# A change to a kernel

A Trainium2 kernel in Tile. Each change is traced through the code before it is run; then its result is given, and at the end why.

## The inputs

From the reference program:

~~~python
D_MODEL = 2048
BATCH = 1
SEQ = 256
DEPTH = 1
GRID_W = 64
CTX_LEN = 256
D_CONV = 2048
CONV_WIDTH = 31
D_RNN = 2048
RNN_BLOCKS = 16
RNN_BW = D_RNN // RNN_BLOCKS
SHORT_CONV = 4
LRU_C = 8.0
EPS = 1e-6
SPLITS = [D_CONV, 2 * D_CONV, 3 * D_CONV, 3 * D_CONV + D_RNN, 3 * D_CONV + 2 * D_RNN,
          3 * D_CONV + 2 * D_RNN + D_MODEL]
D_IN = 3 * D_CONV + 2 * D_RNN + 2 * D_MODEL
RX0 = 3 * D_CONV
RX1 = RX0 + D_RNN
kernel_name = "hybrid_conformer_rglru_dit_block"
_drawn_inputs = setup_inputs
def setup_inputs(seed: int = 0) -> dict:
    key = jax.random.key(seed)
    ks = jax.random.split(key, 24)
    f32 = jnp.float32
    nrm = lambda k, shape, s: jax.random.normal(k, shape, f32) * s
    a0 = jax.random.uniform(ks[20], (DEPTH, 2, D_RNN), f32, 0.9, 0.999)
    s0 = a0 ** (1.0 / LRU_C)
    return {
        "x": nrm(ks[0], (BATCH, SEQ, D_MODEL), 1.0),
        "c": nrm(ks[1], (BATCH, D_MODEL), 1.0),
        "ctx": nrm(ks[2], (BATCH, CTX_LEN, D_MODEL), 1.0),
        "c_ctx": nrm(ks[3], (D_MODEL,), 1.0),
        "w_ada": nrm(ks[4], (DEPTH, D_MODEL, 3 * D_MODEL), 0.5 * D_MODEL ** -0.5),
        "b_ada": nrm(ks[5], (DEPTH, 3 * D_MODEL), 0.01),
        "norm_g": 1.0 + nrm(ks[6], (DEPTH, D_MODEL), 0.05),
        "w_in": nrm(ks[7], (DEPTH, D_MODEL, D_IN), D_MODEL ** -0.5),
        "b_in": nrm(ks[8], (DEPTH, D_IN), 0.01),
        "conv_dw": nrm(ks[9], (DEPTH, CONV_WIDTH, D_CONV), CONV_WIDTH ** -0.5),
        "conv_dw_b": nrm(ks[10], (DEPTH, D_CONV), 0.01),
        "conv_ln_g": 1.0 + nrm(ks[11], (DEPTH, D_CONV), 0.05),
        "conv_ln_b": nrm(ks[12], (DEPTH, D_CONV), 0.01),
        "w_conv_out": nrm(ks[13], (DEPTH, D_CONV, D_MODEL), D_CONV ** -0.5),
        "rnn_conv": nrm(ks[14], (DEPTH, 2, SHORT_CONV, D_RNN), SHORT_CONV ** -0.5),
        "rnn_conv_b": nrm(ks[15], (DEPTH, 2, D_RNN), 0.01),
        "rnn_w_r": nrm(ks[16], (DEPTH, 2, RNN_BLOCKS, RNN_BW, RNN_BW), RNN_BW ** -0.5),
        "rnn_b_r": nrm(ks[17], (DEPTH, 2, D_RNN), 0.01),
        "rnn_w_i": nrm(ks[18], (DEPTH, 2, RNN_BLOCKS, RNN_BW, RNN_BW), RNN_BW ** -0.5),
        "rnn_b_i": nrm(ks[19], (DEPTH, 2, D_RNN), 0.01),
        "rnn_lam": jnp.log(s0) - jnp.log1p(-s0),
        "w_rnn_out": nrm(ks[21], (DEPTH, D_RNN, D_MODEL), D_RNN ** -0.5),
        "w_o": nrm(ks[22], (DEPTH, D_MODEL, D_MODEL), D_MODEL ** -0.5),
        "final_g": 1.0 + nrm(ks[23], (D_MODEL,), 0.05),
    }
def setup_inputs(seed=0):
    import zlib
    import numpy as np
    out = dict(_drawn_inputs(seed))
    spreads = {}
    factors = {'b_ada': 4.516,
     'norm_g': 3.827,
     'b_in': 6.527,
     'conv_dw_b': 8.0,
     'conv_ln_g': 8.0,
     'conv_ln_b': 61.501,
     'rnn_conv_b': 7.09,
     'rnn_b_r': 64.0,
     'rnn_b_i': 51.813}
    for name, (base, spread) in spreads.items():
        noise = np.random.default_rng([zlib.crc32(name.encode()), seed]).standard_normal(out[name].shape)
        drawn = base * np.exp(spread * noise) if base else spread * noise
        out[name] = __import__('jax').numpy.asarray(drawn.astype(out[name].dtype))
    for name, factor in factors.items():
        out[name] = (out[name] * factor).astype(out[name].dtype)
    return out
~~~

## The kernel

This version passes the check below.

~~~python
from collections import deque
from contextlib import ExitStack
import concourse.bass as bass
import concourse.tile as tile
from concourse import mybir
from concourse._compat import with_exitstack
F32 = mybir.dt.float32
F32R = mybir.dt.float32r
AF = mybir.ActivationFunctionType
ALU = mybir.AluOpType
PSUM = bass.MemoryType.PSUM
ADD, MUL, SUB = ALU.add, ALU.mult, ALU.subtract
P = 128
KT = 16
T = 256
GW = 64
CW = 31
NEARLY = 6
XRB = 5
EPS = 1e-6
BUD_XR, BUD_ZR, BUD, BUD_LN = 10.5, 3.0, 3.0, 2.6
BA, BG, BZC, BXR, BZR, BGC, BGR = 0, 16, 32, 48, 64, 80, 96
_PCOLS = {}
_n = 0
for _name, _w in (("b_in", 112), ("b_ada", 96), ("norm_g", 32), ("dw", KT * CW), ("dwb", KT), ("lng", KT),
                  ("lnb", KT), ("rconv", 2 * 4 * KT), ("rcb", 2 * KT), ("br", 2 * KT), ("bi", 2 * KT),
                  ("lam", 2 * KT), ("fg", KT), ("sel", 2), ("cc", 2 * KT)):
    _PCOLS[_name] = (_n, _w)
    _n += _w
NPAR = _n
def block_order():
    seq = [("in", BXR + m) for m in range(NEARLY, KT)]
    seq += [("in", BZR + m) for m in range(KT)]
    seq += [("in", BGR + m) for m in range(KT)]
    for m in range(KT):
        seq += [("in", BA + m), ("in", BG + m)]
    seq += [("rnn", m) for m in range(KT)]
    seq += [("in", BZC + m) for m in range(KT)]
    seq += [("in", BGC + m) for m in range(KT)]
    seq += [("conv", m) for m in range(KT)]
    seq += [("o", m) for m in range(KT)]
    return seq
@with_exitstack
def block_kernel(ctx, tc, xcat, par, wada, wearly, wall, wgate, out):
    nc = tc.nc
    V, A, PE, SP = nc.vector, nc.scalar, nc.tensor, nc.sync
    const = ctx.enter_context(tc.tile_pool(name="const", bufs=1))
    wraw_p = ctx.enter_context(tc.tile_pool(name="wraw", bufs=4))
    whl_p = ctx.enter_context(tc.tile_pool(name="whl", bufs=4))
    ps = ctx.enter_context(tc.tile_pool(name="ps", bufs=6, space=PSUM))
    ps1 = ctx.enter_context(tc.tile_pool(name="ps1", bufs=1, space=PSUM))
    def psum(name):
        return ps.tile([P, 512], F32, tag="b", name=name)
    pt = const.tile([P, NPAR], F32, name="pt")
    SP.dma_start(out=pt, in_=par)
    def pc(name, i, n=1):
        a, w = _PCOLS[name]
        return pt[:, a + i:a + i + n]
    def pall(name):
        a, w = _PCOLS[name]
        return pt[:, a:a + w]
    ones = const.tile([P, P], F32, name="ones")
    V.memset(ones, 1.0 / 2048.0)
    epst = const.tile([P, 1], F32, name="epst")
    V.memset(epst, EPS)
    csil = const.tile([P, KT, 32], F32, name="csil")
    V.memset(csil, 0.0)
    A.activation(out=csil[:, :, 0:2], in_=pall("cc").rearrange("p (k v) -> p k v", v=2), func=AF.Silu)
    sh2 = const.tile([P, KT, 2], F32, name="sh2")
    sc2 = const.tile([P, KT, 2], F32, name="sc2")
    gth = const.tile([P, KT, 2], F32, name="gth")
    hbin = const.tile([P, 112], F32, name="hbin")
    V.tensor_scalar(out=hbin, in0=pall("b_in"), scalar1=0.5, scalar2=None, op0=MUL)
    hdw = pall("dw")
    V.tensor_scalar(out=hdw, in0=hdw, scalar1=0.5, scalar2=None, op0=MUL)
    hbr = const.tile([P, 2 * KT], F32, name="hbr")
    V.tensor_scalar(out=hbr, in0=pall("br"), scalar1=0.5, scalar2=None, op0=MUL)
    hbi = const.tile([P, 2 * KT], F32, name="hbi")
    V.tensor_scalar(out=hbi, in0=pall("bi"), scalar1=0.5, scalar2=None, op0=MUL)
    m4sp = const.tile([P, 2 * KT], F32, name="m4sp")
    p2sp = const.tile([P, 2 * KT], F32, name="p2sp")
    sp_a = const.tile([P, 2 * KT], F32, name="sp_a")
    sp_b = const.tile([P, 2 * KT], F32, name="sp_b")
    sp_c = const.tile([P, 2 * KT], F32, name="sp_c")
    lam = pall("lam")
    A.activation(out=sp_a, in_=lam, func=AF.Abs)
    A.activation(out=sp_a, in_=sp_a, func=AF.Exp, scale=-1.0)
    V.tensor_scalar(out=sp_b, in0=sp_a, scalar1=2.0, scalar2=None, op0=ADD)
    V.reciprocal(out=sp_b, in_=sp_b)
    V.tensor_tensor(out=sp_a, in0=sp_a, in1=sp_b, op=MUL)
    V.tensor_tensor(out=sp_b, in0=sp_a, in1=sp_a, op=MUL)
    V.tensor_scalar(out=sp_c, in0=sp_b, scalar1=1.0 / 17, scalar2=1.0 / 15, op0=MUL, op1=ADD)
    for d in (13, 11, 9, 7, 5, 3, 1):
        V.tensor_tensor(out=sp_c, in0=sp_c, in1=sp_b, op=MUL)
        V.tensor_scalar(out=sp_c, in0=sp_c, scalar1=1.0 / d, scalar2=None, op0=ADD)
    V.tensor_tensor(out=sp_c, in0=sp_c, in1=sp_a, op=MUL)
    V.tensor_scalar(out=sp_a, in0=lam, scalar1=-1.0, scalar2=0.0, op0=MUL, op1=ALU.max)
    V.scalar_tensor_tensor(out=sp_c, in0=sp_c, scalar=2.0, in1=sp_a, op0=MUL, op1=ADD)
    V.tensor_scalar(out=m4sp, in0=sp_c, scalar1=-4.0, scalar2=None, op0=MUL)
    V.tensor_scalar(out=p2sp, in0=sp_c, scalar1=2.0, scalar2=None, op0=MUL)
    xh = const.tile([P, KT, 2, T], F32R, name="xh")
    xl = const.tile([P, KT, 2, T], F32R, name="xl")
    hp = const.tile([P, 2 * KT, T], F32, name="hp")
    hbuf, p2 = hp[:, :KT, :], hp[:, KT:, :]
    xr_ = hp.rearrange("p (k s) t -> p k (s t)", s=2)
    def split(hi, lo, src):
        A.activation(out=hi, in_=src, func=AF.Copy)
        V.tensor_tensor(out=lo, in0=src, in1=hi.bitcast(F32), op=SUB)
    def load(src):
        raw = wraw_p.tile([P, 1024], F32, tag="raw", name="raw")
        SP.dma_start(out=raw, in_=src)
        return raw
    def wsplit(raw):
        hi = whl_p.tile([P, 1024], F32R, tag="whi", name="whi")
        lo = whl_p.tile([P, 1024], F32R, tag="wlo", name="wlo")
        split(hi, lo, raw)
        return hi, lo
    def rsqrt(dst, tmp, src):
        A.activation(out=dst, in_=src, func=AF.Sqrt, bias=epst)
        V.reciprocal(out=dst, in_=dst)
        V.tensor_tensor(out=tmp, in0=dst, in1=dst, op=MUL)
        V.scalar_tensor_tensor(out=tmp, in0=src, scalar=EPS, in1=tmp, op0=ADD, op1=MUL)
        V.tensor_scalar(out=tmp, in0=tmp, scalar1=-0.5, scalar2=1.5, op0=MUL, op1=ADD)
        V.tensor_tensor(out=dst, in0=dst, in1=tmp, op=MUL)
    def ada_mms(acc, raw, rnd):
        for i in range(2):
            k = 2 * rnd + i
            q = k % 4
            PE.matmul(out=acc[32 * q:32 * q + 32, :], lhsT=csil[:, k, :], rhs=raw[:, 512 * i:512 * i + 512],
                      start=(k < 4), stop=(k >= 12), tile_position=(0, 32 * q))
    def ada_fin(acc, row_p, g):
        row = row_p.tile([P, 512], F32, tag="row", name="row")
        V.tensor_copy(row, acc)
        tp = ps1.tile([P, 4, 2], F32, tag="tp", name="tp")
        for i in range(4):
            PE.matmul(out=tp[:, i, :], lhsT=row[:, 128 * i:128 * i + 128], rhs=pall("sel"), start=True, stop=True)
        j, grp = g % 4, g // 4
        dst = (sh2, sc2, gth)[grp][:, 4 * j:4 * j + 4, :]
        V.tensor_tensor(out=dst, in0=tp, in1=pc("b_ada", 8 * g, 8).rearrange("p (k v) -> p k v", v=2), op=ADD)
        if grp == 1:
            V.scalar_tensor_tensor(out=dst, in0=dst, scalar=1.0,
                                   in1=pc("norm_g", 8 * j, 8).rearrange("p (k v) -> p k v", v=2),
                                   op0=ADD, op1=MUL)
        if grp == 2:
            V.tensor_scalar(out=dst, in0=dst, scalar1=0.5, scalar2=None, op0=MUL)
    def mm3(acc, first, last, triples):
        n = len(triples)
        for i, (w, x) in enumerate(triples):
            PE.matmul(out=acc, lhsT=w, rhs=x, start=(first and i == 0), stop=(last and i == n - 1))
    acc0 = [psum(f"xr{m}") for m in range(NEARLY)]
    with ExitStack() as st:
        sp = st.enter_context(tc.tile_pool(name="start", bufs=1))
        ada_p = st.enter_context(tc.tile_pool(name="ada", bufs=8))
        row_p = st.enter_context(tc.tile_pool(name="row", bufs=2))
        def ada_chunk(g):
            acc = ps1.tile([P, 512], F32, tag="ada", name="ada")
            for rnd in range(8):
                raw = ada_p.tile([P, 1024], F32, tag="ada", name="adaraw")
                SP.dma_start(out=raw, in_=wada[g, rnd])
                ada_mms(acc, raw, rnd)
            ada_fin(acc, row_p, g)
        for i in range(4):
            SP.dma_start(out=xr_[:, 4 * i:4 * i + 4, :], in_=xcat[:, 4 * i:4 * i + 4, :])
        ms = ps1.tile([P, 512], F32, tag="tp", name="ms")
        for k in range(KT):
            sq = row_p.tile([P, 512], F32, tag="sq", name="sq")
            A.activation(out=sq, in_=xr_[:, k, :], func=AF.Square)
            PE.matmul(out=ms, lhsT=ones, rhs=sq, start=(k == 0), stop=(k == KT - 1))
        rinv = sp.tile([P, 512], F32, name="rinv")
        rtmp = sp.tile([P, 512], F32, name="rtmp")
        rms = sp.tile([P, 512], F32, name="rms")
        V.tensor_copy(rms, ms)
        rsqrt(rinv, rtmp, rms)
        for j in range(4):
            ada_chunk(j)
            ada_chunk(4 + j)
            wt = [load(wearly[j, i]) for i in range(NEARLY // 2)]
            for k in range(4 * j, 4 * j + 4):
                xk = xr_[:, k, :]
                V.tensor_tensor(out=xk, in0=xk, in1=rinv, op=MUL)
                for s in range(2):
                    V.tensor_scalar(out=xk[:, T * s:T * s + T], in0=xk[:, T * s:T * s + T],
                                    scalar1=sc2[:, k, 1 - s:2 - s], scalar2=sh2[:, k, 1 - s:2 - s],
                                    op0=MUL, op1=ADD)
                split(xh[:, k].rearrange("p s t -> p (s t)"), xl[:, k].rearrange("p s t -> p (s t)"), xk)
            for i in range(NEARLY // 2):
                hi, lo = wsplit(wt[i])
                for b in range(2):
                    m = 2 * i + b
                    tr3 = []
                    for kk in range(4):
                        c = 512 * b + 128 * kk
                        k = 4 * j + kk
                        tr3 += [(hi[:, c:c + 128], xh[:, k]), (hi[:, c:c + 128], xl[:, k])]
                    for kk in range(4):
                        c = 512 * b + 128 * kk
                        tr3 += [(lo[:, c:c + 128], xh[:, 4 * j + kk])]
                    mm3(acc0[m].rearrange("p (s t) -> p s t", s=2), j == 0, j == 3, tr3)
    seq = block_order()
    NS = len(seq)
    raws, parts = {}, {}
    def stage_load(s):
        if s < NS:
            raws[s] = [load(wall[s, h]) for h in range(2)]
    def stage_split(s, h):
        if s < NS:
            parts[s, h] = wsplit(raws[s][h])
    def block_mms(s, acc, movh, movl, half):
        hi, lo = parts.pop((s, half))
        tr3 = []
        for kk in range(8):
            k = 8 * half + kk
            w = hi[:, 128 * kk:128 * kk + 128]
            tr3 += [(w, movh(k)), (w, movl(k))]
        for kk in range(8):
            tr3 += [(lo[:, 128 * kk:128 * kk + 128], movh(8 * half + kk))]
        mm3(acc, half == 0, half == 1, tr3)
    both = (lambda k: xh[:, k], lambda k: xl[:, k])
    lat = (lambda k: xh[:, k, 1, :], lambda k: xl[:, k, 1, :])
    ctxp = (lambda k: xh[:, k, 0, :], lambda k: xl[:, k, 0, :])
    side = deque()
    carry = [0.0]
    def run_side(budget):
        carry[0] += budget
        while side and carry[0] > 0:
            cost, f = side.popleft()
            f()
            carry[0] -= cost
        if not side:
            carry[0] = min(carry[0], 0.0)
    ph1 = ExitStack()
    rp = ph1.enter_context(tc.tile_pool(name="rnn", bufs=2))
    XR, GW_, HU = {}, {}, {}
    emitted = [-1]
    have_h, have_z = set(), set()
    def seg(t, d):
        v = t.rearrange("p (s t) -> p s t", s=2)
        return v if d == 0 else v[:, ::-1, :]
    def tap(d, j, m):
        return pc("rconv", (d * 4 + j) * KT + m)
    def r_evac(m, acc):
        while emitted[0] < 2 * (m - XRB) + 2:
            run_side(0.5)
        xr = XR[m] = rp.tile([P, 2, T], F32, tag="xr", name="xr", bufs=XRB)
        A.activation(out=xr, in_=acc.rearrange("p (s t) -> p s t", s=2), func=AF.Identity,
                     bias=pc("b_in", BXR + m))
        for h in (2 * m, 2 * m + 1):
            r_tick(h)
        if m == KT - 1:
            for h in range(2 * KT, 2 * KT + 5):
                r_tick(h)
    def r_first(h):
        m, d = h // 2, h % 2
        xc = rp.tile([P, 512], F32, tag="xc", name="xc", bufs=5)
        HU[h] = {"xc": xc}
        A.activation(out=seg(xc, d), in_=XR[m], func=AF.Identity, scale=tap(d, 0 if d else 3, m),
                     bias=pc("rcb", d * KT + m))
        if d == 0:
            gw = GW_[m] = rp.tile([P, 512], F32, tag="gw", name="gw", bufs=1)
            SP.dma_start(out=gw, in_=wgate[m])
    def r_tap(h, j):
        m, d = h // 2, h % 2
        xr, xc = XR[m], seg(HU[h]["xc"], d)
        if d == 0:
            o, i, w = xc[:, :, j:], xr[:, :, :T - j], tap(0, 3 - j, m)
        else:
            o, i, w = xc[:, :, :T - j], xr[:, :, j:], tap(1, j, m)
        V.scalar_tensor_tensor(out=o, in0=i, scalar=w, in1=o, op0=MUL, op1=ADD)
    def r_split_hi(h):
        m, d = h // 2, h % 2
        u = HU[h]
        u["ch"] = rp.tile([P, 512], F32R, tag="ch", name="ch", bufs=2)
        u["cl"] = rp.tile([P, 512], F32R, tag="cl", name="cl", bufs=2)
        A.activation(out=u["ch"], in_=u["xc"], func=AF.Copy)
    def r_split_g(m):
        gh = rp.tile([P, 512], F32R, tag="gh", name="gh", bufs=1)
        gl = rp.tile([P, 512], F32R, tag="gl", name="gl", bufs=1)
        split(gh, gl, GW_[m])
        GW_[m] = (gh, gl)
    def r_split_lo(h):
        u = HU[h]
        V.tensor_tensor(out=u["cl"], in0=u["xc"], in1=u["ch"].bitcast(F32), op=SUB)
    def r_gates(h):
        m, d = h // 2, h % 2
        u = HU[h]
        gh, gl = GW_[m]
        ch, cl = u["ch"], u["cl"]
        u["tr"] = rp.tile([P, 512], F32, tag="tr", name="tr", bufs=4)
        u["ti"] = rp.tile([P, 512], F32, tag="ti", name="ti", bufs=3)
        u["a"] = rp.tile([P, 512], F32, tag="a", name="a", bufs=2)
        i = h % 2 * KT + m
        for q, dst, hb in ((0, u["tr"], hbr), (1, u["ti"], hbi)):
            acc = psum("gate")
            c = 128 * (2 * d + q)
            mm3(acc, True, True, [(gh[:, c:c + 128], ch), (gh[:, c:c + 128], cl), (gl[:, c:c + 128], ch)])
            A.activation(out=dst, in_=acc, func=AF.Tanh, scale=0.5, bias=hb[:, i:i + 1])
        A.activation(out=u["a"], in_=u["tr"], func=AF.Exp, scale=m4sp[:, i:i + 1], bias=m4sp[:, i:i + 1])
        A.activation(out=u["tr"], in_=u["tr"], func=AF.Tanh, scale=p2sp[:, i:i + 1], bias=p2sp[:, i:i + 1])
        if d == 1:
            for g in (h - 1, h):
                A.activation(out=HU[g]["tr"], in_=HU[g]["tr"], func=AF.Sqrt)
    def r_mul(h, i):
        u = HU[h]
        if i == 0:
            V.scalar_tensor_tensor(out=u["tr"], in0=u["a"], scalar=1.0, in1=u["tr"], op0=ADD, op1=MUL)
        elif i == 1:
            V.scalar_tensor_tensor(out=u["ti"], in0=u["ti"], scalar=1.0, in1=u["xc"], op0=ADD, op1=MUL)
        else:
            V.tensor_tensor(out=u["ti"], in0=u["ti"], in1=u["tr"], op=MUL)
    def r_scan(h):
        u = HU[h]
        r = (lambda t: t) if h % 2 == 0 else (lambda t: t[:, ::-1])
        V.tensor_tensor_scan(out=r(u["tr"]), data0=r(u["a"]), data1=r(u["ti"]), initial=0.0, op0=MUL, op1=ADD)
    def r_sum(h):
        m = h // 2
        f, b = HU.pop(h - 1)["tr"], HU.pop(h)["tr"]
        del XR[m], GW_[m]
        have_h.add(m)
        if m not in have_z:
            V.tensor_tensor(out=hbuf[:, m], in0=f[:, T:], in1=b[:, :T], op=ADD)
        else:
            hs = rp.tile([P, T], F32, tag="hs", name="hs", bufs=1)
            V.tensor_tensor(out=hs, in0=f[:, T:], in1=b[:, :T], op=ADD)
            hz_product(m, hs)
    def hz_product(m, other):
        V.scalar_tensor_tensor(out=other, in0=other, scalar=0.25, in1=hbuf[:, m], op0=MUL, op1=MUL)
        split(xh[:, m, 0, :], xl[:, m, 0, :], other)
    def r_tick(t):
        s5, s3, s2, s1 = (x if 0 <= x < 2 * KT else None for x in (t - 5, t - 3, t - 2, t - 1))
        def add(x, cost, f, *args):
            if x is not None:
                side.append((cost, lambda: f(x, *args)))
        add(s2, 0.0, r_split_hi)
        add(s5, 0.66, r_mul, 0)
        add(s1, 0.66, r_tap, 1)
        add(s5, 0.66, r_mul, 1)
        add(s1, 0.66, r_tap, 2)
        add(s5, 0.6, r_mul, 2)
        add(s1, 0.66, r_tap, 3)
        add(s5, 0.6, r_scan)
        add(s2, 0.6, r_split_lo)
        if s5 is not None and s5 % 2:
            add(s5, 1.2, r_sum)
        add(s3, 0.0, r_gates)
        if s2 is not None and s2 % 2 == 0:
            side.append((0.6, lambda: r_split_g(s2 // 2)))
        if t < 2 * KT:
            side.append((0.0, lambda: r_first(t)))
        side.append((0.0, lambda: emitted.__setitem__(0, t)))
    def evac_zr(m, acc):
        tz = rp.tile([P, T], F32, tag="tz", name="tz", bufs=2)
        zz = hbuf[:, m] if m not in have_h else rp.tile([P, T], F32, tag="hs", name="zz", bufs=1)
        A.activation(out=tz, in_=acc, func=AF.Tanh, scale=0.5, bias=hbin[:, BZR + m:BZR + m + 1])
        A.activation(out=zz, in_=acc, func=AF.Identity, bias=pc("b_in", BZR + m))
        V.scalar_tensor_tensor(out=zz, in0=tz, scalar=1.0, in1=zz, op0=ADD, op1=MUL)
        have_z.add(m)
        if m in have_h:
            hz_product(m, zz)
    def slot(s, mov, N, budget):
        acc = psum(f"acc{s}")
        view = acc[:, :N] if N == T else acc.rearrange("p (s t) -> p s t", s=2)
        stage_load(s + 2)
        for h in range(2):
            block_mms(s, view, *mov, h)
            stage_split(s + 1, h)
            run_side(budget / 2)
        return acc if N == 512 else acc[:, :N]
    s = 0
    stage_load(0)
    for h in range(2):
        stage_split(0, h)
    stage_load(1)
    for m in range(NEARLY):
        r_evac(m, acc0[m])
    for m in range(NEARLY, KT):
        r_evac(m, slot(s, both, 512, BUD_XR))
        s += 1
    for m in range(KT):
        evac_zr(m, slot(s, lat, T, BUD_ZR))
        s += 1
    for m in range(KT):
        acc = slot(s, lat, T, BUD)
        A.activation(out=p2[:, m], in_=acc, func=AF.Tanh, scale=0.5, bias=hbin[:, BGR + m:BGR + m + 1])
        s += 1
    run_side(1e9)
    ph1.close()
    ph2 = ExitStack()
    cp = ph2.enter_context(tc.tile_pool(name="conv", bufs=1))
    tp2 = ph2.enter_context(tc.tile_pool(name="ctmp", bufs=2))
    vb = hbuf
    cv = cp.tile([P, KT, T], F32, name="cv")
    zc = cp.tile([P, KT, T], F32, name="zc")
    tgc = vb
    av = {}
    def conv_ops(ms):
        ops = []
        def first(m):
            A.activation(out=cv[:, m], in_=vb[:, m], func=AF.Identity,
                         scale=hdw[:, m * CW + 15:m * CW + 16], bias=pc("dwb", m))
        def tapop(m, j):
            d = j - 15
            n = GW - abs(d)
            o0, i0 = max(0, -d), max(0, d)
            o = cv[:, m].rearrange("p (r c) -> p r c", c=GW)[:, :, o0:o0 + n]
            i = vb[:, m].rearrange("p (r c) -> p r c", c=GW)[:, :, i0:i0 + n]
            V.scalar_tensor_tensor(out=o, in0=i, scalar=hdw[:, m * CW + j:m * CW + j + 1], in1=o, op0=MUL, op1=ADD)
        for m in ms:
            ops.append((0.0, lambda m=m: first(m)))
        for j in range(CW):
            if j != 15:
                for m in ms:
                    ops.append((0.37, lambda m=m, j=j: tapop(m, j)))
        return ops
    def evac_a(m, acc):
        av[m] = tp2.tile([P, T], F32, tag="av", name="av")
        A.activation(out=av[m], in_=acc, func=AF.Identity, bias=pc("b_in", BA + m))
    def evac_g(m, acc):
        tg = tp2.tile([P, T], F32, tag="tg", name="tg")
        A.activation(out=tg, in_=acc, func=AF.Tanh, scale=0.5, bias=hbin[:, BG + m:BG + m + 1])
        V.scalar_tensor_tensor(out=vb[:, m], in0=tg, scalar=1.0, in1=av.pop(m), op0=ADD, op1=MUL)
    for m in range(KT):
        evac_a(m, slot(s, lat, T, BUD))
        s += 1
        evac_g(m, slot(s, lat, T, BUD))
        if m % 2:
            side.extend(conv_ops((m - 1, m)))
        s += 1
    for m in range(KT):
        acc = slot(s, ctxp, T, BUD)
        V.scalar_tensor_tensor(out=p2[:, m], in0=p2[:, m], scalar=1.0, in1=acc, op0=ADD, op1=MUL)
        s += 1
    for m in range(KT):
        acc = slot(s, lat, T, BUD)
        A.activation(out=zc[:, m], in_=acc, func=AF.Silu, bias=pc("b_in", BZC + m))
        s += 1
    run_side(1e9)
    rstd = tp2.tile([P, T], F32, tag="rstd", name="rstd", bufs=1)
    mean = tp2.tile([P, T], F32, tag="mean", name="mean", bufs=1)
    var = tp2.tile([P, T], F32, tag="var", name="var", bufs=1)
    mps = ps1.tile([P, T], F32, tag="tp", name="mps")
    for m in range(KT):
        PE.matmul(out=mps, lhsT=ones, rhs=cv[:, m], start=(m == 0), stop=(m == KT - 1))
    V.tensor_copy(mean, mps)
    vps = ps1.tile([P, T], F32, tag="tp", name="vps")
    def ln_center(m):
        V.tensor_tensor(out=cv[:, m], in0=cv[:, m], in1=mean, op=SUB)
        sq = tp2.tile([P, T], F32, tag="sq", name="sq")
        A.activation(out=sq, in_=cv[:, m], func=AF.Square)
        PE.matmul(out=vps, lhsT=ones, rhs=sq, start=(m == 0), stop=(m == KT - 1))
    def ln_rstd():
        V.tensor_copy(var, vps)
        rsqrt(rstd, mean, var)
    def ln_a(m):
        V.tensor_tensor(out=cv[:, m], in0=cv[:, m], in1=rstd, op=MUL)
        A.activation(out=cv[:, m], in_=cv[:, m], func=AF.Silu, scale=pc("lng", m), bias=pc("lnb", m))
    def ln_b(m):
        V.tensor_tensor(out=cv[:, m], in0=cv[:, m], in1=zc[:, m], op=MUL)
        split(xh[:, m, 0, :], xl[:, m, 0, :], cv[:, m])
    for m in range(KT):
        side.append((0.4, lambda m=m: ln_center(m)))
    side.append((5.0, ln_rstd))
    for m in range(KT + 1):
        if m < KT:
            side.append((0.4, lambda m=m: ln_a(m)))
        if m:
            side.append((0.8, lambda m=m: ln_b(m - 1)))
    for m in range(KT):
        acc = slot(s, lat, T, BUD_LN)
        A.activation(out=tgc[:, m], in_=acc, func=AF.Tanh, scale=0.5, bias=hbin[:, BGC + m:BGC + m + 1])
        s += 1
    run_side(1e9)
    def gt_chunk(g):
        acc = ps1.tile([P, 512], F32, tag="ada", name="ada")
        for rnd in range(8):
            ada_mms(acc, load(wada[g, rnd]), rnd)
        ada_fin(acc, tp2, g)
    for m in range(KT):
        acc = slot(s, ctxp, T, 0.0)
        V.scalar_tensor_tensor(out=tgc[:, m], in0=tgc[:, m], scalar=1.0, in1=acc, op0=ADD, op1=MUL)
        V.tensor_tensor(out=p2[:, m], in0=p2[:, m], in1=tgc[:, m], op=ADD)
        split(xh[:, m, 1, :], xl[:, m, 1, :], p2[:, m])
        if m % 4 == 1:
            gt_chunk(8 + m // 4)
        s += 1
    fps = ps1.tile([P, T], F32, tag="tp", name="fps")
    for m in range(KT):
        xt = tp2.tile([P, T], F32, tag="xt", name="xt")
        SP.dma_start(out=xt, in_=xcat[:, m, T:])
        acc = slot(s, lat, T, 0.0)
        V.scalar_tensor_tensor(out=vb[:, m], in0=acc, scalar=gth[:, m, 0:1], in1=xt, op0=MUL, op1=ADD)
        sq = tp2.tile([P, T], F32, tag="sq", name="sq")
        A.activation(out=sq, in_=vb[:, m], func=AF.Square)
        PE.matmul(out=fps, lhsT=ones, rhs=sq, start=(m == 0), stop=(m == KT - 1))
        A.activation(out=vb[:, m], in_=vb[:, m], func=AF.Copy, scale=pc("fg", m))
        s += 1
    V.tensor_copy(var, fps)
    rsqrt(rstd, mean, var)
    for i in range(4):
        o = vb[:, 4 * i:4 * i + 4]
        V.tensor_tensor(out=o, in0=o, in1=rstd.unsqueeze(1).to_broadcast([P, 4, T]), op=MUL)
        SP.dma_start(out=out[:, 4 * i:4 * i + 4, :], in_=o)
    ph2.close()
def _pack(i):
    import numpy as np
    def cols(a):
        a = np.asarray(a)
        return np.moveaxis(a.reshape(a.shape[:-1] + (-1, P)), -1, 0)
    sel = np.zeros((P, 2), np.float32)
    for q in range(4):
        for v in range(2):
            sel[32 * q + v, v] = 1.0
    two = lambda a: np.repeat(cols(a)[:, :, None], 2, axis=2)
    cc = np.stack([cols(i["c"][0]), cols(i["c_ctx"])], axis=2)
    parts = {
        "b_in": cols(i["b_in"][0]), "b_ada": two(i["b_ada"][0]), "norm_g": two(i["norm_g"][0]),
        "dw": np.moveaxis(cols(i["conv_dw"][0]), 1, 2), "dwb": cols(i["conv_dw_b"][0]),
        "lng": cols(i["conv_ln_g"][0]), "lnb": cols(i["conv_ln_b"][0]),
        "rconv": cols(i["rnn_conv"][0]), "rcb": cols(i["rnn_conv_b"][0]), "br": cols(i["rnn_b_r"][0]),
        "bi": cols(i["rnn_b_i"][0]), "lam": cols(i["rnn_lam"][0]), "fg": cols(i["final_g"]),
        "sel": sel, "cc": cc,
    }
    par = np.concatenate([parts[n].reshape(P, -1) for n in _PCOLS], axis=1)
    xcat = np.concatenate([cols(i["ctx"][0]).transpose(0, 2, 1), cols(i["x"][0]).transpose(0, 2, 1)], axis=2)
    wada = i["w_ada"][0].reshape(8, 2, P, 12, 512).transpose(3, 0, 2, 1, 4).reshape(12, 8, P, 1024)
    def tiles(w):
        return w.reshape(KT, P, -1, P).transpose(2, 1, 0, 3)
    mats = {"in": tiles(i["w_in"][0]), "conv": tiles(i["w_conv_out"][0]), "rnn": tiles(i["w_rnn_out"][0]),
            "o": tiles(i["w_o"][0])}
    wall = np.stack([mats[a][m].reshape(P, 2, 1024).transpose(1, 0, 2) for a, m in block_order()])
    e = mats["in"][BXR:BXR + NEARLY].reshape(NEARLY // 2, 2, P, 4, 4 * P)
    wearly = e.transpose(3, 0, 2, 1, 4).reshape(4, NEARLY // 2, P, 1024)
    g = np.stack([i["rnn_w_r"][0], i["rnn_w_i"][0]], axis=1)
    wgate = g.transpose(2, 3, 0, 1, 4).reshape(KT, P, 512)
    return {"xcat": xcat, "par": par, "wada": wada, "wearly": wearly, "wall": wall, "wgate": wgate}
def kernel(**inputs):
    import numpy as _np
    import concourse.bacc as _bacc
    import concourse.tile as _tile
    from concourse import mybir as _mybir
    from concourse.bass_utils import run_bass_kernel_spmd as _run
    nc = _bacc.Bacc("TRN2", target_bir_lowering=False, num_devices=1)
    arrays, args = {}, []
    for name, a in _pack({k: _np.asarray(v) for k, v in inputs.items()}).items():
        a = _np.ascontiguousarray(a)
        arrays[f"in_{name}_dram"] = a
        args.append(nc.dram_tensor(f"in_{name}_dram", a.shape, _mybir.dt.from_np(a.dtype), kind="ExternalInput").ap())
    args.append(nc.dram_tensor("out_0_dram", (P, KT, T), _mybir.dt.float32, kind="ExternalOutput").ap())
    with _tile.TileContext(nc) as tc:
        with tc.manual_schedule():
            block_kernel(tc, *args)
    r = _run(nc, [arrays], core_ids=[0])
    o = r.results[0]["out_0_dram"]
    return _np.ascontiguousarray(o.transpose(2, 1, 0).reshape(1, T, KT * P))
~~~

## The check

Each version is built for the chip and then run in the instruction-level simulator with its race detector on. The run must end, and the outputs must be finite and agree with the reference within bounds. A version can fail by a data race, a semaphore race, a deadlock, NaN or inf, wrong values, a read of memory that it has not written, or a refusal by the build. The simulator fills memory that was never written with NaN and refuses most reads of bytes that still belong to an earlier tile. Tile gives a tile its slot at its first write; tiles of one tag take their slots in the order in which the code first writes them, while other ready work may be reordered; a deadlock over slots is found when the kernel is built. The race detector takes semaphore waits and drains, with what follows from them, as order. Queue order serves between TensorE's matmuls and transposes, except in the row-tile case below; on another engine it does not order a compute instruction's write after an earlier compute instruction's read, whatever the distance. It also counts as data races, when nothing orders them, two engines on one PSUM bank and 32-partition quadrant, reads included; two matmuls from different row tiles of one tiling mode into one bank and quadrant; and two Pool instructions in which different Q7 cores both read or both write the same 16 partitions, the cores being counted from each operand's start partition. A wait on an engine's compute instruction covers its earlier compute instructions. Most reads of SBUF or PSUM bytes last written under another tensor's name are refused, padding included.

## Change 1, to the kernel above

~~~diff
--- before.py
+++ after.py
@@ -152,13 +152,6 @@
         sp = st.enter_context(tc.tile_pool(name="start", bufs=1))
         ada_p = st.enter_context(tc.tile_pool(name="ada", bufs=8))
         row_p = st.enter_context(tc.tile_pool(name="row", bufs=2))
-        def ada_chunk(g):
-            acc = ps1.tile([P, 512], F32, tag="ada", name="ada")
-            for rnd in range(8):
-                raw = ada_p.tile([P, 1024], F32, tag="ada", name="adaraw")
-                SP.dma_start(out=raw, in_=wada[g, rnd])
-                ada_mms(acc, raw, rnd)
-            ada_fin(acc, row_p, g)
         for i in range(4):
             SP.dma_start(out=xr_[:, 4 * i:4 * i + 4, :], in_=xcat[:, 4 * i:4 * i + 4, :])
         ms = ps1.tile([P, 512], F32, tag="tp", name="ms")
@@ -171,10 +164,7 @@
         rms = sp.tile([P, 512], F32, name="rms")
         V.tensor_copy(rms, ms)
         rsqrt(rinv, rtmp, rms)
-        for j in range(4):
-            ada_chunk(j)
-            ada_chunk(4 + j)
-            wt = [load(wearly[j, i]) for i in range(NEARLY // 2)]
+        def early(j, wt):
             for k in range(4 * j, 4 * j + 4):
                 xk = xr_[:, k, :]
                 V.tensor_tensor(out=xk, in0=xk, in1=rinv, op=MUL)
@@ -183,19 +173,36 @@
                                     scalar1=sc2[:, k, 1 - s:2 - s], scalar2=sh2[:, k, 1 - s:2 - s],
                                     op0=MUL, op1=ADD)
                 split(xh[:, k].rearrange("p s t -> p (s t)"), xl[:, k].rearrange("p s t -> p (s t)"), xk)
-            for i in range(NEARLY // 2):
-                hi, lo = wsplit(wt[i])
-                for b in range(2):
-                    m = 2 * i + b
-                    tr3 = []
-                    for kk in range(4):
-                        c = 512 * b + 128 * kk
-                        k = 4 * j + kk
-                        tr3 += [(hi[:, c:c + 128], xh[:, k]), (hi[:, c:c + 128], xl[:, k])]
-                    for kk in range(4):
-                        c = 512 * b + 128 * kk
-                        tr3 += [(lo[:, c:c + 128], xh[:, 4 * j + kk])]
-                    mm3(acc0[m].rearrange("p (s t) -> p s t", s=2), j == 0, j == 3, tr3)
+            w2 = [wsplit(w) for w in wt]
+            def products(m):
+                hi, lo = w2[m // 2]
+                tr3 = []
+                for kk in range(4):
+                    c = 512 * (m % 2) + 128 * kk
+                    k = 4 * j + kk
+                    tr3 += [(hi[:, c:c + 128], xh[:, k]), (hi[:, c:c + 128], xl[:, k])]
+                for kk in range(4):
+                    c = 512 * (m % 2) + 128 * kk
+                    tr3 += [(lo[:, c:c + 128], xh[:, 4 * j + kk])]
+                mm3(acc0[m].rearrange("p (s t) -> p s t", s=2), j == 0, j == 3, tr3)
+            return [lambda m=m: products(m) for m in range(NEARLY)]
+        todo = []
+        for j in range(4):
+            for i, g in enumerate((4 + j, j)):
+                acc = ps1.tile([P, 512], F32, tag="ada", name="ada")
+                for rnd in range(8):
+                    raw = ada_p.tile([P, 1024], F32, tag="ada", name="adaraw")
+                    SP.dma_start(out=raw, in_=wada[g, rnd])
+                    ada_mms(acc, raw, rnd)
+                    if rnd % 3 == 1 and todo:
+                        todo.pop(0)()
+                ada_fin(acc, row_p, g)
+            for f in todo:
+                f()
+            todo = early(j, [load(wearly[j, i]) for i in range(NEARLY // 2)])
+        s = 0
+        for f in todo:
+            f()
     seq = block_order()
     NS = len(seq)
     raws, parts = {}, {}
@@ -356,20 +363,33 @@
         have_z.add(m)
         if m in have_h:
             hz_product(m, zz)
+    gt = {"n": None}
+    def gt_step():
+        n = gt["n"]
+        if n is None or n >= 32:
+            return
+        if n % 8 == 0:
+            gt["acc"] = ps1.tile([P, 512], F32, tag="ada", name="ada")
+        ada_mms(gt["acc"], load(wada[8 + n // 8, n % 8]), n % 8)
+        if n % 8 == 7:
+            ada_fin(gt["acc"], tp2, 8 + n // 8)
+        gt["n"] = n + 1
     def slot(s, mov, N, budget):
         acc = psum(f"acc{s}")
         view = acc[:, :N] if N == T else acc.rearrange("p (s t) -> p s t", s=2)
-        stage_load(s + 2)
+        stage_load(s + 3)
+        gt_step()
         for h in range(2):
             block_mms(s, view, *mov, h)
-            stage_split(s + 1, h)
+            stage_split(s + 2, h)
             run_side(budget / 2)
         return acc if N == 512 else acc[:, :N]
     s = 0
-    stage_load(0)
-    for h in range(2):
-        stage_split(0, h)
-    stage_load(1)
+    for i in range(2):
+        stage_load(i)
+        for h in range(2):
+            stage_split(i, h)
+    stage_load(2)
     for m in range(NEARLY):
         r_evac(m, acc0[m])
     for m in range(NEARLY, KT):
@@ -418,6 +438,7 @@
         tg = tp2.tile([P, T], F32, tag="tg", name="tg")
         A.activation(out=tg, in_=acc, func=AF.Tanh, scale=0.5, bias=hbin[:, BG + m:BG + m + 1])
         V.scalar_tensor_tensor(out=vb[:, m], in0=tg, scalar=1.0, in1=av.pop(m), op0=ADD, op1=MUL)
+    gt["n"] = 0
     for m in range(KT):
         evac_a(m, slot(s, lat, T, BUD))
         s += 1
@@ -442,12 +463,19 @@
         PE.matmul(out=mps, lhsT=ones, rhs=cv[:, m], start=(m == 0), stop=(m == KT - 1))
     V.tensor_copy(mean, mps)
     vps = ps1.tile([P, T], F32, tag="tp", name="vps")
+    lsq = {}
     def ln_center(m):
         V.tensor_tensor(out=cv[:, m], in0=cv[:, m], in1=mean, op=SUB)
-        sq = tp2.tile([P, T], F32, tag="sq", name="sq")
+        sq = tp2.tile([P, T], F32, tag="sq", name="sq", bufs=3)
         A.activation(out=sq, in_=cv[:, m], func=AF.Square)
-        PE.matmul(out=vps, lhsT=ones, rhs=sq, start=(m == 0), stop=(m == KT - 1))
+        lsq[m] = sq
+        ln_var(m - 2)
+    def ln_var(m):
+        if m >= 0:
+            PE.matmul(out=vps, lhsT=ones, rhs=lsq.pop(m), start=(m == 0), stop=(m == KT - 1))
     def ln_rstd():
+        ln_var(KT - 2)
+        ln_var(KT - 1)
         V.tensor_copy(var, vps)
         rsqrt(rstd, mean, var)
     def ln_a(m):
@@ -469,18 +497,11 @@
         A.activation(out=tgc[:, m], in_=acc, func=AF.Tanh, scale=0.5, bias=hbin[:, BGC + m:BGC + m + 1])
         s += 1
     run_side(1e9)
-    def gt_chunk(g):
-        acc = ps1.tile([P, 512], F32, tag="ada", name="ada")
-        for rnd in range(8):
-            ada_mms(acc, load(wada[g, rnd]), rnd)
-        ada_fin(acc, tp2, g)
     for m in range(KT):
         acc = slot(s, ctxp, T, 0.0)
         V.scalar_tensor_tensor(out=tgc[:, m], in0=tgc[:, m], scalar=1.0, in1=acc, op0=ADD, op1=MUL)
         V.tensor_tensor(out=p2[:, m], in0=p2[:, m], in1=tgc[:, m], op=ADD)
         split(xh[:, m, 1, :], xl[:, m, 1, :], p2[:, m])
-        if m % 4 == 1:
-            gt_chunk(8 + m // 4)
         s += 1
     fps = ps1.tile([P, T], F32, tag="tp", name="fps")
     for m in range(KT):
@@ -488,11 +509,14 @@
         SP.dma_start(out=xt, in_=xcat[:, m, T:])
         acc = slot(s, lat, T, 0.0)
         V.scalar_tensor_tensor(out=vb[:, m], in0=acc, scalar=gth[:, m, 0:1], in1=xt, op0=MUL, op1=ADD)
-        sq = tp2.tile([P, T], F32, tag="sq", name="sq")
+        sq = tp2.tile([P, T], F32, tag="sq", name="sq", bufs=3)
         A.activation(out=sq, in_=vb[:, m], func=AF.Square)
-        PE.matmul(out=fps, lhsT=ones, rhs=sq, start=(m == 0), stop=(m == KT - 1))
+        if m:
+            PE.matmul(out=fps, lhsT=ones, rhs=sqp, start=(m == 1), stop=False)
+        sqp = sq
         A.activation(out=vb[:, m], in_=vb[:, m], func=AF.Copy, scale=pc("fg", m))
         s += 1
+    PE.matmul(out=fps, lhsT=ones, rhs=sqp, start=False, stop=True)
     V.tensor_copy(var, fps)
     rsqrt(rstd, mean, var)
     for i in range(4):
~~~

### Trace

1. The hunks, in order.
 - `ada_chunk` is removed; its loop moves inline.
 - The early products become a list `todo` of six closures, run during the next j. Touched: `whl_p` tags "whi"/"wlo", `wraw_p` tag "raw", `xh`/`xl`, the six `acc0` banks, and the "ada" bank.
 - The ada order per j becomes (4+j, j).
 - New `gt_step`: one wada round per slot, with a "raw" tile from `load`, the "ada" and "tp" banks, and `tp2` tag "row".
 - `slot` now loads s+3 and splits s+2; the prologue splits blocks 0 and 1 and loads 2.
 - `gt["n"] = 0` is set before the conv loop.
 - `ln_center` delays its matmul by two through `lsq`; "sq" gets bufs=3.
 - `gt_chunk` is removed.
 - The final sum of squares is delayed by one through `sqp`.

2. Early products: do all closures run, and with the right tiles? At j=0 `todo` is empty, then `early(0, ...)` makes six. At j=1, `rnd % 3 == 1` holds at rounds 1, 4, 7, so two chunks pop six and `for f in todo` finds none. The same holds at j=2 and j=3; the last six run after the loop. Each call of `early` has its own `j` and `w2`, and `m=m` binds m. Start falls on j == 0, stop on j == 3, as before. Each j writes only its own four k of `xh`, so delayed reads see final bytes. Closed.

3. Slots in the early part. "whi" and "wlo" have 4 slots and `early(j)` writes 3 of each. Before `early(j+1)` all six products of j are already emitted, so the old three tiles release without needing later work. "raw" takes 3 loads per j, read by the `wsplit` calls inside `early`; the next three loads come after those reads. "ada" raws have 8 slots, each read at once by `ada_mms`. Closed.

4. PSUM in the early part: six `acc0` banks plus "ada" and "tp" make 8. Can the interleaved products clear partial sums in the ada bank? By the Trainium skill's PSUM page, the first matmul's clearing reaches only its own 2 KiB bank and written quadrants; `acc0[m]` and `acc` are different banks. Within the ada bank each of the four quadrants starts once, at k < 4. `ada_fin` copies the bank before the next "ada" tile is written. For g = 4+j, `dst` is `sc2[:, 4*j:4*j+4]`; for g = j it is `sh2`. Both precede `early(j)`, so swapping them changes no value. Closed.

5. Split pipeline without gt. Prologue: blocks 0 and 1 are split (4 "whi" tiles live) and block 2 is loaded (2 "raw" live). Slot 0 loads block 3, so raws (2,0), (2,1), (3,0), (3,1) are live: all 4 slots. `block_mms(0, half 0)` then reads parts (0,0), and `stage_split(2, 0)` writes a fifth "whi", whose slot comes from those earlier matmuls. That is satisfiable in program order. It reads raw (2,0) and frees it. At slot 1, raws (3,0), (3,1) are live and block 4 fills the other two. The pattern repeats with exactly 4 raws and exactly 4 hi/lo pairs live at the start of `block_mms`. The last blocks are guarded by `s < NS`. Closed, with no spare slot.

6. Now gt. `gt["n"] = 0` comes at s = 10 + 16 + 16 = 42. In slot 42:
 - raws (44,0), (44,1) were loaded in slot 41 and are unsplit;
 - `stage_load(s + 3)` writes raws (45,0), (45,1): 4 of 4 slots in use;
 - `gt_step()` calls `load(wada[8 + n // 8, n % 8])`, a fifth "raw", call it G.
 Which emitted reader frees a slot for G? Raw (43,1) was already split in slot 41 and its slot was reused by block 45. The earliest release among the four live raws is raw (44,0), read only by `stage_split(44, 0)`, which stands after `gt_step` and after `block_mms(42, ..., 0)`.

7. Could that split run while G waits? It must write a new "whi" and "wlo". Live there are (42,0), (42,1), (43,0), (43,1): 4 of 4. The first to free is (42,0), read by the matmuls of `block_mms(42, ..., 0)`. Those stand on TensorE after `ada_mms(gt["acc"], ...)`, whose `rhs=raw` is G. The chain is: the G DMA waits for the split of (44,0); the split waits for the matmuls of (42,0); in program order those stand behind the ada matmuls; the ada matmuls wait for G. It is a cycle. The Trainium skill's tensor-engine page states that MATMULs start and complete in program order and only LDWEIGHTS is pulled ahead, so the hardware does not break it.

8. Can the builder's order break it? If ready work were reordered, `block_mms(42, ..., 0)` could be placed before the ada matmuls, and the chain would unwind. The kernel is built under `with tc.manual_schedule():`, which points to each engine keeping the written order. The passing code is also laid out for that: `r_evac` has `while emitted[0] < 2 * (m - XRB) + 2` so that readers of the old "xr" tile are emitted before the new one is written, and `r_tick` places `r_split_g` before `r_first`, which rewrites the one-slot "gw". In written order, G's slot has no release emitted before its first write. The old `gt_chunk` ran after a slot, with only two raws live, so it always found a free one. The inner reading of `manual_schedule` is not printed and remains the one uncertainty.

9. Remaining gt accesses. 32 steps cover slots 42 to 73, ending before `mps` takes "tp". `gth` is complete well before its reads. `tp2` exists before `gt["n"] = 0`. Closed apart from step 7.

10. LN: `ln_center(m)` emits the matmul of m-2; `ln_rstd` emits 14 and 15. Start is at 0 and stop at 15. "sq" of m reuses m-3, whose matmul was emitted in `ln_center(m-1)`. Closed.

11. Final sum: at m = 1..15 the previous `sqp` is used with start at m == 1, and `sqp` of 15 follows the loop with stop=True. That makes 16 terms, at most two "sq" held of 3. The growth is 1 KiB per partition, in the second phase, where tags come to about 200 KiB of the 208 usable. Closed.

12. Weighing: the arithmetic, banks and delayed sums hold. The one fault is the fifth "raw" tile in slot 42, with all four slots owned by tiles whose readers are emitted later and behind its own consumer. In written order this is certain and is met when the kernel is built. The forecast is a deadlock over slots.

Verdict before the run: it deadlocks (chance of passing: 6 in 100).

### Result

The version deadlocked.

~~~text
DeadlockException: Deadlock detected!
Tile whi_4830 (needed by I-4832, InstActivation from kernel.py::107) is waiting for a slot of tag 'whi' (without tag= or offset=, a tile's tag is its name) of pool 'whl' (bufs=4); all of that tag's slots are held by whi_4692, whi_4720, whi_4754, whi_4782.
Tile raw_4802 (needed by I-4803, InstDMACopy from kernel.py::111) is waiting for a slot of tag 'raw' (without tag= or offset=, a tile's tag is its name) of pool 'wraw' (bufs=4); all of that tag's slots are held by raw_4726, raw_4728, raw_4797, raw_4799.
If the tiles on a line above must be live at the same time, raise bufs= for their tag or give some of them another tag.
  line 572, in kernel: with _tile.TileContext(nc) as tc:
~~~

## Trying a fix

Steps 6 and 7 found this: raw_4802 is G, raw_4726, raw_4728, raw_4797 and raw_4799 hold blocks 44 and 45, and whi_4830 is the stuck split of (44,0). The repair writes G after slot 42's splits, needing no fifth buffer.

~~~diff
--- before.py
+++ after.py
@@ -379,9 +379,9 @@
         view = acc[:, :N] if N == T else acc.rearrange("p (s t) -> p s t", s=2)
         stage_load(s + 3)
-        gt_step()
         for h in range(2):
             block_mms(s, view, *mov, h)
             stage_split(s + 2, h)
             run_side(budget / 2)
+        gt_step()
         return acc if N == 512 else acc[:, :N]
     s = 0
~~~

After both splits only the two raws of block s+3 are live, so G takes a free slot. The next slot's two loads take the fourth slot and G's, whose ada matmuls are already emitted. No space is added, and the 32 steps still end in slot 73, before mps takes "tp" and before gth is read. The remaining risk is a second fault in the delayed sums, which look complete. Chance of passing: 91 in 100.

The patched version passed the check.

The run confirms that writing the gate step after both splits ends the deadlock and that no second fault shows, though the patched version was not run on a chip. It cures the fault and adds no buffer. It gives up the gate load's place ahead of the block's matmuls, and the next slot's second load now waits for the ada matmuls. A tag of its own in `tp2` with `bufs=1` would be another place; with that pool's two buffers its 8 KiB would take the 205,312 bytes per partition past the 208 KiB or so that are usable. No run tried it.

## Why change 1 failed

A load into a full tag is safe only if some holder's readers can run without the new tile's own consumer. In slot 42 the first such reader needs a "whi" slot that TensorE releases only behind that consumer. The slot count and the wait for readers come from the code and the message. Before the change, `gt_chunk` ran after both splits, and each later round reused slots whose readers were already written.

On a chip. The build stops while the instructions are being ordered, so no program exists and nothing reaches a chip.

The trace in hindsight. The forecast was right, and by the real cause. Steps 6 and 7 decided it, and both hold. Step 8 partly rested on a guess about `manual_schedule`, which it marked as open. The result settles that doubt for this case: the builder did not move `block_mms(42, ..., 0)` ahead of the ada matmuls to unwind the chain. The passing run of the patched version agrees, since it moves only the place of `gt_step()`. The sum in step 11, about 200 KiB, recounts to 205,312 bytes.

To carry over. When a prefetch is deepened or a new load is put into a tag, count the live tiles of that tag at the load. If no slot is free, follow the first release: its reader, the slots that this reader itself needs, and whether the reader, or the release of any of these slots, must wait for the new tile's own consumer.
